# A change to a kernel

A Trainium2 kernel in raw Bass. Each change is traced through the code before it is run; then its result is given, and at the end why.

## The inputs

From the reference program:

~~~python
D_MODEL = 1024
BATCH = 1
SEQ = 512
DEPTH = 2
MLA_HEADS = 8
MLA_NOPE = 64
MLA_ROPE = 32
MLA_V = 64
MLA_Q_RANK = 256
MLA_KV_RANK = 128
ROPE_BASE = 10000.0
Q_BLOCK = 128
POS_MAX_OFFSET = 4096
MLSTM_HEADS = 4
MLSTM_DH = 64
MLSTM_CHUNK = 64
M_INIT = -1e30
SSD_HEADS = 4
SSD_HEADDIM = 64
SSD_GROUPS = 2
SSD_HPG = SSD_HEADS // SSD_GROUPS
SSD_STATE = 128
SSD_CONV = 5
SSD_CHUNK = 128
MLA_OUT = MLA_HEADS * MLA_V
MLSTM_W = MLSTM_HEADS * MLSTM_DH
SSD_INNER = SSD_HEADS * SSD_HEADDIM
MIX_WIDTH = MLA_OUT + MLSTM_W + SSD_INNER
SSD_CONV_DIM = SSD_INNER + 2 * SSD_GROUPS * SSD_STATE
IN_SIZES = (MLA_Q_RANK, MLA_KV_RANK, MLA_ROPE,
            MLSTM_W, MLSTM_W, MLSTM_W, MLSTM_W, 4 * MLSTM_HEADS,
            SSD_INNER, SSD_CONV_DIM, 2 * SSD_HEADS)
IN_WIDTH = sum(IN_SIZES)
N_GROUPS = 4
EXPERTS_PER_GROUP = 4
N_EXPERTS = N_GROUPS * EXPERTS_PER_GROUP
TOP_K = 2
D_EXPERT = 256
DEEPNORM_ALPHA = (2 * DEPTH) ** 0.25
DEEPNORM_BETA = (8 * DEPTH) ** -0.25
def setup_inputs(seed=0):
    out = dict(first_inputs(seed))
    for name, value in second_inputs(seed + 1).items():
        if name != "x":
            out[name + "_2"] = value
    return out
def setup_inputs(seed=0):
    import zlib
    import numpy as np
    out = dict(_drawn_inputs(seed))
    spreads = {}
    factors = {'mla_q_norm': 8.0,
     'mla_kv_norm': 8.0,
     'mlstm_norm': 8.0,
     'ssd_conv_b': 5.749,
     'ssd_d': 8.0,
     'ssd_norm': 6.686,
     'router_group_b': 7.279,
     'router_expert_b': 8.0,
     'norm_mix_w_2': 3.586,
     'gdn_norm_w_2': 17.921,
     'lru_conv_b_2': 8.977,
     'lru_gate_a_b_2': 198.424,
     'lru_gate_x_b_2': 53.082,
     'norm_mlp_w_2': 11.393,
     'final_norm_w_2': 22.054}
    for name, (base, spread) in spreads.items():
        noise = np.random.default_rng([zlib.crc32(name.encode()), seed]).standard_normal(out[name].shape)
        drawn = base * np.exp(spread * noise) if base else spread * noise
        out[name] = __import__('jax').numpy.asarray(drawn.astype(out[name].dtype))
    for name, factor in factors.items():
        out[name] = (out[name] * factor).astype(out[name].dtype)
    return out
~~~

## The kernel

This version passes the check below. Parts that the changes do not touch are left out, as marked.

~~~python
import math
from contextlib import ExitStack, contextmanager
import numpy as np
import concourse.bass as bass
from concourse import mybir
F32 = mybir.dt.float32
F32R = mybir.dt.float32r
I32 = mybir.dt.int32
ALU = mybir.AluOpType
ACT = mybir.ActivationFunctionType
AX = mybir.AxisListType
P = 128
S = 512
NT = S // P
D = 1024
KD = D // P
DEPTH = 2
ALPHA = (2 * DEPTH) ** 0.25
NEG = -1e30
# ... lines 20 to 25 stand in the diff
A_DUP, A_PERM, A_SELR, A_BD, A_N = 0, 64, 192, 704, 832
GR = 40
TERMS = ((0, 0), (0, 1), (1, 0))
class Chain:
    def __init__(self, eng, sem):
        self.eng, self.sem, self.n = eng, sem, 0
    def __call__(self, ins):
        ins.then_inc(self.sem, 1)
        self.n += 1
        self.eng.wait_ge(self.sem, self.n)
@contextmanager
def stage(nc, name, *names):
    with ExitStack() as ctx:
        sems = [ctx.enter_context(nc.semaphore(n)) for n in names]
        with nc.Block(f"{name}_{nc.next_id()}", no_gpsimd_drain=True) as block:
            yield block, sems
        nums = [s.num for s in sems]
        nc.all_engine_barrier(sems_to_clear=range(min(nums), max(nums) + 1))
def rms_parts(act, link, outs, variances, scales, eps, done):
    for out, var, scale in zip(outs, variances, scales):
        link(act.activation(out, var, ACT.Ln, scale=scale, bias=eps))
    for out in outs:
        act.activation(out, out, ACT.Exp, scale=-0.5).then_inc(done, 1)
# ... lines 49 to 52 left out
def constants(nc, m, consts_dram, pos_dram):
    with stage(nc, "constants", "pool_step", "const_in", "pos_in", "dve_step", "angle", "sine", "table", "placed") as (block, sems):
        pool_step, const_in, pos_in, dve_step, angle, sine, table, placed = sems
        @block.sync
        def _(sp):
            sp.dma_start(m.X[:, :, :], m.x_dram.rearrange("(t p) d -> p t d", p=P)).then_inc(const_in, 16)
            sp.dma_start(m.CC[:, :], consts_dram).then_inc(const_in, 16)
            sp.dma_start(m.AUX[:, :], m.d["aux"]).then_inc(const_in, 16)
            sp.wait_ge(const_in, 48)
        @block.gpsimd
        def _(pool):
            link = Chain(pool, pool_step)
            link(pool.memset(m.ident[:, :], 0.0))
            link(pool.affine_select(out=m.ident[:, :], in_=m.ident[:, :], compare_op=ALU.not_equal, fill=1.0,
                                    base=0, pattern=[[-1, P]], channel_multiplier=1))
            link(pool.memset(m.ones[:, :], 1.0))
            link(pool.memset(m.zeros[:, :], 0.0))
            for d, sign in ((0, 1), (1, -1)):
# ... lines 71 to 81 stand in the diff
            dve.wait_ge(pos_in, 16)
            dve.wait_ge(const_in, 48)
            r = slice(64, 128)
# ... lines 85 to 88 left out
            link(dve.tensor_scalar(k, ang, 1.0 / (2 * math.pi), m.CC[r, 1:2], ALU.mult, ALU.add))
# ... lines 90 to 95 left out
            dve.sem_inc(angle, 1)
            dve.wait_ge(sine, 1)
            link(dve.tensor_scalar(m.TAB[r, :], k, m.CC[r, 3:4], None, ALU.mult))
            dve.sem_inc(table, 1)
# ... lines 100 to 102 left out
        def _(pe):
            pe.wait_ge(const_in, 48)
            pe.wait_ge(table, 1)
            pe.matmul(m.ps[0][:, :], m.AUX[64:128, A_PERM:A_PERM + P], m.TAB[64:128, :], start=True, stop=True).then_inc(placed, 1)
        @block.scalar
        def _(act):
            act.dma_start(m.posi[:, :], pos_dram.to_broadcast([P, S])).then_inc(pos_in, 16)
            act.wait_ge(angle, 1)
            act.activation(m.kk[64:128, :], m.ang[64:128, :], ACT.Sin).then_inc(sine, 1)
# ... lines 112 to 114 left out
        def _(sp):
            if params:
                n = params(sp, param_in)
            if loads:
                loads(sp)
            if params:
                sp.wait_ge(param_in, 16 * n)
        @block.tensor
        def _(pe):
            for k in range(KD):
                for t in range(NT):
                    last = pe.transpose(m.ps[k][:, t * P:(t + 1) * P], m.X[:, t, k * P:(k + 1) * P], m.ident[:, :])
                last.then_inc(transposed, 1)
        @block.scalar
        def _(act):
            chunks = range(KD) if XS else range(0, KD, 2)
            for k in chunks:
                act.wait_ge(transposed, k + 1)
                act.copy(XS[:, 0, k, :] if XS else m.XT[:, k, :], m.ps[k][:, :]).then_inc(xt_act, 1)
            act.wait_ge(xt_act, len(chunks))
# ... lines 135 to 146 left out
def in_projection(nc, m, layer, mx, XS, WS):
    names = ("unit_done", "home", "w_high", "w_low", "conv_step", "margins", "conv_done", "silu_done", "act_step", "biased", "abs_ready", "log_ready",
             "gate_step", "max_ready", "rows_ready", "cleared")
    with stage(nc, "in_projection", *names) as (block, sems):
# ... lines 151 to 158 left out
        def _(sp):
            for i in range(4, NB):
                sp.wait_ge(w_low, i - 3)
                sp.dma_start(m.raw[:, i % 4, :], m.d["w_in"][bass.ds(layer, 1), i].rearrange("a p n -> p (a n)")).then_inc(m.raw_in[i % 4], 16)
            sp.wait_ge(w_low, NB)
            sp.dma_start(m.w_mla, m.d["w_mla"][bass.ds(layer, 1)].rearrange("a p n -> p (a n)")).then_inc(m.mla_in, 16)
# ... lines 165 to 203 left out
        def _(act):
            link = Chain(act, act_step)
            for i in range(NB):
# ... lines 207 to 210 left out
                if i == 2:
# ... lines 212 to 217 left out
                    act.sem_inc(biased, 1)
# ... lines 219 to 235 left out
        def _(dve):
            link = Chain(dve, conv_step)
            gate = Chain(dve, gate_step)
            def convolve(c):
# ... lines 240 to 246 left out
                dve.sem_inc(conv_done, 1)
# ... lines 248 to 256 left out
            for c in range(6):
# ... lines 258 to 267 left out
                if c == 5:
# ... lines 269 to 277 left out
                    dve.tensor_tensor(mx.EM[R, :], CS, mx.NM[R, :], ALU.add).then_inc(max_ready, 1)
                    gate(dve.tensor_scalar(mx.NM[R, :], mx.NM[R, :], -1.0, None, ALU.mult))
                    dve.sem_inc(rows_ready, 1)
# ... lines 281 to 315 left out
def mla(nc, m, layer, mx, a):
# ... lines 317 to 320 left out
    with stage(nc, "mla", *names) as (block, sems):
# ... lines 322 to 328 left out
        def _(sp):
            sp.dma_start(m.gate_dram, mx.NM[0:GR, :]).then_inc(rows_out, 16)
            sp.wait_ge(rows_out, 16)
            for q in range(2):
                sp.dma_start(m.raw[:, 2 + q, :], m.d["w_out"][bass.ds(layer, 1), q].rearrange("a p n -> p (a n)")).then_inc(m.out_in, 16)
# ... lines 334 to 456 left out
def scans(nc, m, mx, g):
# ... lines 458 to 465 left out
    with stage(nc, "scans", *names) as (block, sems):
# ... lines 467 to 479 left out
        def _(sp):
            for s in range(NS):
                if s >= 4:
                    sp.wait_ge(decay, 4 * (s - 3))
                sp.dma_start(g.ROW[:, s % 4, :], m.gate_dram[row_of[s]:row_of[s] + 1, :].to_broadcast([P, S])).then_inc(row_in[s % 4], 16)
# ... lines 485 to 507 left out
        def _(pe):
            def base(b, j):
# ... lines 510 to 528 left out
            def y_sum(c):
# ... lines 530 to 532 left out
                pe.matmul((A, B)[c][:, :], m.ones[:, :], g.YQ[:, c, :], start=True, stop=True).then_inc(y_sums, 1)
# ... lines 534 to 566 left out
        def _(act):
            def number_home(s):
                kind, h, d, b = streams[s]
# ... lines 570 to 607 left out
        def _(dve):
            link = Chain(dve, dve_step)
            def denominators(s):
                kind, h, d, b = streams[s]
# ... lines 612 to 615 left out
                else:
                    dve.wait_ge(den_home, s - 1)
                    dve.tensor_tensor(g.DEN[rows, :], g.DEN[rows, :], m.ps[6 + d][rows, :], ALU.add).then_inc(den_home, 1)
# ... lines 619 to 683 left out
def norm_stage(nc, m, ln, layer, XS, WS):
    names = ("rows_in", "raw_in", "w_high", "w_low", "xt_high", "xt_low", "tile_done", "dve_step", "var_ready", "inv_ready", "scaled", "pool_step")
    with stage(nc, "norm_stage", *names) as (block, sems):
        rows_in, raw_in, w_high, w_low, xt_high, xt_low, tile_done, dve_step, var_ready, inv_ready, scaled, pool_step = sems
# ... lines 688 to 690 left out
        def _(sp):
            if XS:
                for q in (2, 3):
                    sp.dma_start(m.raw[:, q - 2, :], m.d["w_out"][bass.ds(layer, 1), q].rearrange("a p n -> p (a n)")).then_inc(raw_in, 16)
                    sp.wait_ge(raw_in, 16 * (q - 1))
            sp.dma_start(ln.GB[:, :], m.d["rows"][bass.ds(layer, 1), at:at + 2 * D].to_broadcast([P, 2 * D])).then_inc(rows_in, 16)
            sp.wait_ge(rows_in, 16)
# ... lines 698 to 714 left out
        def _(dve):
# ... lines 716 to 720 left out
            for n, tiles in enumerate(groups):
# ... lines 722 to 729 left out
                dve.sem_inc(var_ready, 1)
# ... lines 731 to 733 left out
                for t in tiles:
# ... lines 735 to 738 left out
                    dve.sem_inc(scaled, 1)
# ... lines 740 to 756 left out
        def _(pool):
            link = Chain(pool, pool_step)
# ... lines 759 to 761 left out
                    pool.tensor_tensor(WS[:, q, 1, :], m.raw[:, (q + 2) % 4, :], WS[:, q, 0, :].bitcast(F32), ALU.subtract).then_inc(w_low, 1)
            pool.wait_ge(rows_in, 16)
            for t in range(NT):
# ... lines 765 to 777 stand in the diff
        @block.tensor
        def _(pe):
            for t in range(NT):
                for k in range(KD):
# ... lines 782 to 787 stand in the diff
            def wide(x, n=4):
                return x.rearrange("p (t a) -> p t a", a=1).to_broadcast([P, NT, n])
            def first_max(hot, top, x):
                link(dve.reduce_max(top, x, AX.X))
                link(dve.tensor_tensor(hot, x, wide(top), ALU.is_equal))
                link(dve.tensor_tensor(hot, hot, m.CC[:, 4:8].rearrange("p (a n) -> p a n", a=1).to_broadcast([P, NT, 4]), ALU.mult))
                link(dve.reduce_max(r.t1[:, :], hot, AX.X))
                link(dve.tensor_tensor(hot, hot, wide(r.t1[:, :]), ALU.is_equal))
            lg = r.LG
            dve.wait_ge(logits_done, 1)
# ... lines 798 to 801 left out
            for g in range(NGR):
                hot = r.hg[:, :, g:g + 1].to_broadcast([P, NT, 4])
                part = lg[:, :, 4 + 4 * g:8 + 4 * g]
                if g == 0:
                    link(dve.tensor_tensor(r.el[:, :, :], part, hot, ALU.mult))
                else:
                    link(dve.tensor_tensor(r.h2[:, :, :], part, hot, ALU.mult))
                    link(dve.tensor_tensor(r.el[:, :, :], r.el[:, :, :], r.h2[:, :, :], ALU.add))
            first_max(r.h1[:, :, :], r.m1[:, :], r.el[:, :, :])
            link(dve.scalar_tensor_tensor(out=r.el[:, :, :], in0=r.h1[:, :, :], scalar=NEG, in1=r.el[:, :, :], op0=ALU.mult, op1=ALU.add))
            first_max(r.h2[:, :, :], r.m2[:, :], r.el[:, :, :])
# ... lines 813 to 820 stand in the diff
            link(dve.tensor_tensor(r.gm[:, :], r.gm[:, :], r.m1[:, :], ALU.mult))
# ... lines 822 to 891 stand in the diff
                    sp.wait_ge(gate_up, e - 3)
                sp.dma_start(r.GU[b], m.d["w_exp"][bass.ds(layer, 1), e, :, 0:GU].rearrange("a p n -> p (a n)")).then_inc(gu_in[b], 16)
                if e >= 4:
                    sp.wait_ge(down, 2 * (e - 3))
                sp.dma_start(r.DN[:, b, :], m.d["w_exp"][bass.ds(layer, 1), e, :, GU:].rearrange("a p n -> p (a n)")).then_inc(dn_in[b], 16)
# ... lines 897 to 913 stand in the diff
            for e in range(NE):
                if e + 3 < NE:
                    gather(e + 3)
                scatter(e)
            for b in range(2):
                pool.wait_ge(ye_out[b], 16 * (NE // 2))
            pool.dma_reset(range(xe_in0.num, ye_out1.num + 1))
        @block.tensor
        def _(pe):
            def rows_t(e):
                pe.wait_ge(xe_in[e % 2], 16 * (e // 2 + 1))
                if e:
                    pe.wait_ge(xe_act, e)
                    pe.wait_ge(xe_dve, e)
                for half in range(2):
                    for k in range(4):
                        last = pe.transpose(m.ps[half][:, k * P:(k + 1) * P], r.XE[:, e % 2, (4 * half + k) * P:(4 * half + k + 1) * P], m.ident[:, :])
                    last.then_inc(row_t, 1)
            def gate_up_of(e):
                pe.wait_ge(gu_in[e % 4], 16 * (e // 4 + 1))
                pe.wait_ge(xe_act, e + 1)
                pe.wait_ge(xe_dve, e + 1)
# ... lines 936 to 948 left out
            def down_of(e):
                pe.wait_ge(dn_in[e % 4], 16 * (e // 4 + 1))
                pe.wait_ge(ht_home, e + 1)
                for half in range(2):
                    if e:
                        pe.wait_ge((ye_act, ye_dve)[half], e)
                    for f in range(2):
# ... lines 956 to 965 stand in the diff
                    rows_t(e + 2)
                hidden_t(e)
            down_of(NE - 1)
        @block.scalar
        def _(act):
            def rows_home(e):
                act.wait_ge(row_t, 2 * e + 1)
                if e >= 4:
                    act.wait_ge(gate_up, e - 3)
                act.copy(m.XT[:, 0:4, e % 4 * P:(e % 4 + 1) * P], m.ps[0][:, :].rearrange("p (k n) -> p k n", k=4)).then_inc(xe_act, 1)
# ... lines 976 to 997 left out
        def _(dve):
            def rows_home(e):
                dve.wait_ge(row_t, 2 * e + 2)
                if e >= 4:
                    dve.wait_ge(gate_up, e - 3)
                dve.tensor_copy(m.XT[:, 4:8, e % 4 * P:(e % 4 + 1) * P], m.ps[1][:, :].rearrange("p (k n) -> p k n", k=4)).then_inc(xe_dve, 1)
            def out_home(e):
                dve.wait_ge(down, 2 * e + 2)
# ... lines 1006 to 1023 stand in the diff
        rows_in, mix_in0, mix_in1, mix_in2, mix_in3, dve_step, var_ready, inv_ready, scaled, pool_step = sems
        mix_in = (mix_in0, mix_in1, mix_in2, mix_in3)
        at = R_L2
        @block.sync
        def _(sp):
            for t in range(NT):
                sp.dma_start(r.MIX[:, t, :], m.mixed_dram.rearrange("(s c) d -> s (c d)", c=2)[t * P:(t + 1) * P, :]).then_inc(mix_in[t], 16)
                if t == 0:
                    sp.dma_start(ln.GB[:, :], m.d["rows"][bass.ds(layer, 1), at:at + 2 * D].to_broadcast([P, 2 * D])).then_inc(rows_in, 16)
            for t in range(NT):
                sp.wait_ge(mix_in[t], 16)
            sp.wait_ge(rows_in, 16)
        @block.vector
        def _(dve):
            link = Chain(dve, dve_step)
            def normed(t):
# ... lines 1040 to 1045 left out
                dve.sem_inc(scaled, 1)
            for t in range(NT):
# ... lines 1048 to 1053 left out
                dve.sem_inc(var_ready, 1)
# ... lines 1055 to 1058 left out
        def _(act):
            for t in range(NT):
                act.wait_ge(var_ready, t + 1)
                act.activation(ln.IV[:, t:t + 1], ln.MV[:, t, 1:2], ACT.Sqrt, bias=1e-5 / ALPHA ** 2).then_inc(inv_ready, 1)
        @block.gpsimd
        def _(pool):
            link = Chain(pool, pool_step)
            pool.wait_ge(rows_in, 16)
            for t in range(NT):
                pool.wait_ge(scaled, t + 1)
                link(pool.tensor_tensor(m.X[:, t, :], m.X[:, t, :], ln.GB[:, D:2 * D], ALU.add))
# ... lines 1070 to 1072 left out
def rms_transpose(nc, m, n, XS, gain, extra=None):
    names = ("squared", "inv", "act_step", "dve_step", "normed", "transposed", "xt_act", "xt_dve", "param_in")
    with stage(nc, "rms_transpose", *names) as (block, (squared, inv, act_step, dve_step, normed, transposed, xt_act, xt_dve, param_in)):
        @block.sync
        def _(sp):
            if extra:
                sp.wait_ge(param_in, 16 * extra(sp, param_in))
        @block.scalar
        def _(act):
            for t in range(NT):
                act.activation(n.XN[:, t, :], m.X[:, t, :], ACT.Square, accum_out=n.SS[:, t:t + 1]).then_inc(act_step, 1)
# ... lines 1084 to 1106 left out
        def _(pe):
            for k in range(KD):
                for t in range(NT):
                    if k == 0:
                        pe.wait_ge(normed, t + 1)
                    last = pe.matmul(m.ps[k][:, t * P:(t + 1) * P], m.X[:, t, k * P:(k + 1) * P], n.DG[:, t, :], start=True, stop=True)
                last.then_inc(transposed, 1)
def in_projection_2(nc, m, b, q):
    names = ("unit_done", "home_act", "home_dve", "w_high", "w_low", "conv_step", "conv_done", "margins",
             "silu_done", "raw0", "raw1", "raw2", "raw3")
    with stage(nc, "in_projection_2", *names) as (block, (unit_done, home_act, home_dve, w_high, w_low, conv_step, conv_done, margins, silu_done, *raw)):
# ... lines 1118 to 1123 left out
        def _(sp):
            for i in range(NB):
                if i >= 4:
                    sp.wait_ge(w_low, i - 3)
                src = m.d["w_in_2"][i] if i < NB - 1 else m.d["w_gates_2"]
                sp.dma_start(q.ring[:, i % 4, 0:sizes[i]], src).then_inc(raw[i % 4], 16)
# ... lines 1130 to 1164 left out
        def _(dve):
            link = Chain(dve, conv_step)
            for u in range(NU):
# ... lines 1168 to 1170 left out
                for c in (u - 1, u) if u % 2 and u < 12 else ():
# ... lines 1172 to 1181 left out
                    dve.sem_inc(conv_done, 1)
            dve.wait_ge(home_dve, NU // 2)
        @block.gpsimd
        def _(pool):
            pool.memset(q.QB[:, :, 0:3], 0.0).then_inc(margins, 1)
            pool.memset(b.LX[:, :, 0:3], 0.0)
            for i in range(NB):
                n = sizes[i]
                pool.wait_ge(w_high, i + 1)
                pool.tensor_tensor(q.WS[:, i % 2, 1, 0:n], q.ring[:, i % 4, 0:n], q.WS[:, i % 2, 0, 0:n].bitcast(F32), ALU.subtract).then_inc(w_low, 1)
def gdn_prepare(nc, m, b, q):
    names = ("act_step", "dve_step", "squares", "sums", "logs", "inv", "biased", "abs_ready", "log_ready",
             "rows_a", "rows_b", "rows_c", "rows_t")
    with stage(nc, "gdn_prepare", *names) as (block, sems):
        act_step, dve_step, squares, sums, logs, inv, biased, abs_ready, log_ready, rows_a, rows_b, rows_c, rows_t = sems
        R = slice(0, GH)
        @block.vector
        def _(dve):
# ... lines 1200 to 1220 left out
            dve.sem_inc(rows_a, 1)
# ... lines 1222 to 1225 left out
            dve.sem_inc(rows_c, 1)
# ... lines 1227 to 1235 left out
        def _(act):
# ... lines 1237 to 1241 left out
            act.sem_inc(biased, 1)
# ... lines 1243 to 1248 left out
            act.sem_inc(rows_b, 1)
# ... lines 1250 to 1256 left out
        def _(pe):
            for c in range(6):
                pe.wait_ge(squares, c + 1)
                pe.matmul(m.ps[c][:, :], m.ones[:, :], q.SQ[:, c % 2, :], start=True, stop=True).then_inc(sums, 1)
# ... lines 1261 to 1266 left out
            for c in (6, 7):
                pe.wait_ge(squares, c + 1)
                pe.matmul(m.ps[c][:, :], m.ones[:, :], q.SQ[:, c % 2, :], start=True, stop=True).then_inc(sums, 1)
def gdn_matrices(nc, m, b, w):
    names = ("dve_step", "nat_done", "nat_home", "row_done", "row_used", "masked", "decay", "tri_done", "tri_home", "ready")
    with stage(nc, "gdn_matrices", *names) as (block, sems):
        dve_step, nat_done, nat_home, row_done, row_used, masked, decay, tri_done, tri_home, ready = sems
        rows = [b.GC, b.BT, b.EG]
        @block.sync
        def _(sp):
            sp.dma_start(w.LM[:, :, :], m.d["level_masks"]).then_inc(ready, 16)
            sp.wait_ge(ready, 16)
# ... lines 1279 to 1339 left out
        def _(act):
            for h in range(GH):
                act.wait_ge(row_used, 3 * h + 1)
                for c in range(NT):
                    act.activation(w.E[:, c, h, :], w.RM[:, h, c * P:(c + 1) * P], ACT.Exp, bias=b.GN[:, c * GH + h:c * GH + h + 1]).then_inc(decay, 1)
# ... lines 1345 to 1349 left out
        def _(act):
            for h in range(GH):
                act.activation(b.Z[:, h, :], b.Z[:, h, :], ACT.Silu).then_inc(gates_done, 1)
            for c in range(4):
                act.activation(b.LG[:, c, :], b.LG[:, c, :], ACT.Gelu_apprx_tanh).then_inc(gates_done, 1)
            act.wait_ge(gates_done, GH + 4)
# ... lines 1356 to 1398 left out
        w_done, w_home, v_done, v_home, o_done, o_home, s_done, s_home, dve_step = sems
# ... lines 1400 to 1457 left out
        act_step, dve_step, squares, sums, inv = sems
# ... lines 1459 to 1469 left out
        def _(pe):
            for h in range(GH):
                pe.wait_ge(squares, h + 1)
                pe.matmul(m.ps[h][:, :], m.ones[:, :], w.KB[:, h, :], start=True, stop=True).then_inc(sums, 1)
        @block.scalar
        def _(act):
            for h in range(GH):
                act.wait_ge(sums, h + 1)
                act.activation(w.QE[:, h, :], m.ps[h][:, :], ACT.Ln, scale=1.0 / GD, bias=1e-6).then_inc(act_step, 1)
            for h in range(GH):
                act.wait_ge(act_step, h + 1)
                act.activation(w.QE[:, h, :], w.QE[:, h, :], ACT.Exp, scale=-0.5).then_inc(inv, 1)
# ... lines 1482 to 1484 left out
        act_step, dve_step, gate_w_in, gates_done, gates_home, decay_arg, decay_done, root_arg, root_done = sems
        @block.sync
        def _(sp):
            sp.dma_start(u.WA[:, :, :], m.d["lru_w"]).then_inc(gate_w_in, 16)
            sp.wait_ge(gate_w_in, 16)
# ... lines 1490 to 1541 left out
def out_projection_2(nc, m, f):
    names = ("raw_in", "w_high", "w_low", "xt_high", "xt_low", "block_done", "tile_done", "summed")
    with stage(nc, "out_projection_2", *names) as (block, (raw_in, w_high, w_low, xt_high, xt_low, block_done, tile_done, summed)):
        @block.sync
        def _(sp):
            for q in range(4):
                sp.dma_start(f.ring[:, q, :], m.d["w_out_2"][q]).then_inc(raw_in, 16)
                sp.wait_ge(raw_in, 16 * (q + 1))
# ... lines 1550 to 1579 left out
        def _(pool):
            for q in range(4):
                pool.wait_ge(w_high, q + 1)
                pool.tensor_tensor(f.WS[:, q % 2, 1, :], f.ring[:, q, :], f.WS[:, q % 2, 0, :].bitcast(F32), ALU.subtract).then_inc(w_low, 1)
        @block.vector
        def _(dve):
# ... lines 1586 to 1588 left out
            for v in range(2 * NT):
# ... lines 1590 to 1592 left out
                dve.tensor_tensor(m.X[:, t, cols], m.X[:, t, cols], m.ps[v][:, :], ALU.add).then_inc(summed, 1)
            dve.wait_ge(summed, 2 * NT)
def feed_forward(nc, m, f):
    names = ("raw0", "raw1", "raw2", "raw3", "w_high", "w_low", "block_done", "unit_done", "tile_done", "relu_done", "squared", "u_high", "u_low", "summed")
    QB = 8
    with stage(nc, "feed_forward", *names) as (block, sems):
        raw, (w_high, w_low, block_done, unit_done, tile_done, relu_done, squared, u_high, u_low, summed) = sems[:4], sems[4:]
        @block.sync
        def _(sp):
            with sp.Fori(0, 4) as part:
                for q in range(QB):
                    sp.wait_ge(w_low, part * QB + q + 1)
                    src = m.d["w_ff1"] if q < 4 else m.d["w_ff2"]
                    sp.dma_start(f.ring[:, q % 4, :], src[bass.ds(part * 4 + q % 4, 1)].rearrange("a p n -> p (a n)")).then_inc(raw[q % 4], 16)
        @block.scalar
        def _(act):
            act.sem_inc(block_done, 1)
            act.sem_inc(tile_done, 8)
# ... lines 1611 to 1621 left out
        def _(pool):
            pool.sem_inc(w_low, 4)
            with pool.Fori(0, 4) as part:
                for q in range(QB):
                    pool.wait_ge(w_high, part * QB + q + 1)
                    pool.tensor_tensor(f.WS[:, q % 2, 1, :], f.ring[:, q % 4, :], f.WS[:, q % 2, 0, :].bitcast(F32), ALU.subtract).then_inc(w_low, 1)
# ... lines 1628 to 1670 left out
        def _(dve):
            dve.sem_inc(summed, 8)
            with dve.Fori(0, 2) as two:
                for a in range(2):
# ... lines 1675 to 1686 left out
                    for v in range(8):
# ... lines 1688 to 1690 left out
                        dve.tensor_tensor(m.X[:, t, cols], m.X[:, t, cols], m.ps[(mine if half else other) + t][:, :], ALU.add).then_inc(summed, 1)
            dve.wait_ge(summed, 40)
def final_norm(nc, m, n, out):
    names = ("row_in", "act_step", "inv", "dve_step", "finished", "out_done")
    with stage(nc, "final_norm", *names) as (block, (row_in, act_step, inv, dve_step, finished, out_done)):
        @block.sync
        def _(sp):
            sp.dma_start(n.FN[:, :], m.d["final_norm"].to_broadcast([P, D])).then_inc(row_in, 16)
            for t in range(NT):
                sp.wait_ge(finished, t + 1)
                sp.dma_start(out.rearrange("(t p) d -> t p d", p=P)[t], m.X[:, t, :]).then_inc(out_done, 16)
            sp.wait_ge(out_done, 16 * NT)
        @block.scalar
        def _(act):
            for t in range(NT):
                act.activation(n.XN[:, t, :], m.X[:, t, :], ACT.Square, accum_out=n.SS[:, t:t + 1]).then_inc(act_step, 1)
            act.wait_ge(act_step, NT)
            act.activation(n.SS[:, :], n.SS[:, :], ACT.Sqrt, scale=1.0 / D, bias=1e-6).then_inc(inv, 1)
# ... lines 1709 to 1719 left out
def sb(nc, ctx, name, *shape):
    return ctx.enter_context(nc.sbuf_tensor(f"{name}_{nc.next_id()}", list(shape), F32))
def sbr(nc, ctx, name, *shape):
    return ctx.enter_context(nc.sbuf_tensor(f"{name}_{nc.next_id()}", list(shape), F32R))
def build(nc, d, out):
    with ExitStack() as ctx:
        m = Bag()
        m.X = sb(nc, ctx, "X", P, NT, D)
        m.XT = sb(nc, ctx, "XT", P, KD, S)
        m.ident = sb(nc, ctx, "ident", P, P)
        m.ones = sb(nc, ctx, "ones", P, P)
        m.zeros = sb(nc, ctx, "zeros", P, S)
        m.mask = sb(nc, ctx, "mask", P, 2, P)
        m.TRI = sb(nc, ctx, "TRI", P, P)
        m.IOTA = sb(nc, ctx, "IOTA", P, P)
# ... lines 1735 to 1737 left out
        m.CC = sb(nc, ctx, "CC", P, 8)
        m.CP = sb(nc, ctx, "CP", P, K_N)
        m.RP = sb(nc, ctx, "RP", P, 20)
# ... lines 1741 to 1747 stand in the diff
        m.ps = [ctx.enter_context(nc.psum_tensor(f"bank{i}", [P, S], F32)) for i in range(8)]
        m.raw_in = [ctx.enter_context(nc.semaphore(f"raw_in{i}")) for i in range(4)]
# ... lines 1750 to 1757 stand in the diff
                m.posi = c0.enter_context(nc.sbuf_tensor("posi", [P, S], I32))
                constants(nc, m, d["consts"], d["positions"])
            m.raw = sb(nc, c1, "raw", P, 4, KD * 256)
            m.w_mla = m.raw[:, 0:2, :].rearrange("p a n -> p (a n)")[:, 0:3072]
            with nc.Fori(0, DEPTH) as layer:
                one = bass.ds(layer, 1)
# ... lines 1764 to 1766 left out
                def layer_params(sp, sem):
                    sp.dma_start(m.CP[:, 0:C_N], d["cols"][one].rearrange("a p n -> p (a n)")).then_inc(sem, 16)
                    sp.dma_start(m.RP[:, :], d["rows"][one, R_RB:R_RB + 20].to_broadcast([P, 20])).then_inc(sem, 16)
# ... lines 1770 to 1821 left out
                with ExitStack() as c2:
# ... lines 1823 to 1832 left out
                    with ExitStack() as c3:
                        r = Bag()
                        r.LG = sb(nc, c3, "LG", P, NT, 20)
                        r.hg = sb(nc, c3, "hg", P, NT, 4)
                        r.h1 = sb(nc, c3, "h1", P, NT, 4)
                        r.h2 = sb(nc, c3, "h2", P, NT, 4)
                        r.e4 = sb(nc, c3, "e4", P, NT, 4)
                        r.el = sb(nc, c3, "el", P, NT, 4)
                        r.gm = sb(nc, c3, "gm", P, NT)
                        r.m1 = sb(nc, c3, "m1", P, NT)
                        r.m2 = sb(nc, c3, "m2", P, NT)
                        r.t1 = sb(nc, c3, "t1", P, NT)
# ... lines 1845 to 1854 stand in the diff
                            r.DN = sb(nc, c4, "DN", P, 4, 2 * D)
                            r.YE = sb(nc, c4, "YE", P, 2, D)
                            r.H = sb(nc, c4, "H", P, 2, FE)
# ... lines 1858 to 1868 stand in the diff
                nums = [s.num for s in (*m.raw_in, m.mla_in, m.out_in)]
                nc.all_engine_barrier(sems_to_clear=range(min(nums), max(nums) + 1))
        with ExitStack() as c1:
            b = Bag()
            b.Z = sb(nc, c1, "Z", P, 4, S)
            b.LG = sb(nc, c1, "LG", P, 4, S)
            b.LX = sb(nc, c1, "LX", P, 4, S + 3)
# ... lines 1876 to 1925 left out
                w.S = sb(nc, c2, "S", P, GH, P)
# ... lines 1927 to 2082 left out
~~~

## The check

Each version is built for the chip and then run in the instruction-level simulator with its race detector on. The run must end, and the outputs must be finite and agree with the reference within bounds. A version can fail by a data race, a semaphore race, a deadlock, NaN or inf, wrong values, a read of memory that it has not written, or a refusal by the build. The simulator fills memory that was never written with NaN and refuses most reads of bytes that still belong to an earlier tile. The race detector takes semaphore waits and drains, with what follows from them, as order. Queue order serves between TensorE's matmuls and transposes, except in the row-tile case below; on another engine it does not order a compute instruction's write after an earlier compute instruction's read, whatever the distance. It also counts as data races, when nothing orders them, two engines on one PSUM bank and 32-partition quadrant, reads included; two matmuls from different row tiles of one tiling mode into one bank and quadrant; and two Pool instructions in which different Q7 cores both read or both write the same 16 partitions, the cores being counted from each operand's start partition. A wait on an engine's compute instruction covers its earlier compute instructions. Most reads of SBUF or PSUM bytes last written under another tensor's name are refused, padding included.

## Change 1, to the kernel above

~~~diff
--- before.py
+++ after.py
@@ -20,6 +20,7 @@
 HEADS, NOPE, ROPE, VD = 8, 64, 32, 64
 SCALE = (NOPE + ROPE) ** -0.5
 NE, FE = 16, 256
+CHOSEN, NOWHERE = 10000, 4096
 NGR = 4
 C_QN, C_KVN, C_CW, C_CB, C_DS, C_SN, C_SGN, C_SB, C_AL, C_IB, C_MN, C_N = 0, 2, 3, 33, 39, 41, 43, 44, 45, 46, 47, 49
 R_RB, R_L1, R_L2, R_N = 0, 20, 20 + 2 * D, 20 + 4 * D
@@ -71,11 +72,9 @@
                 link(pool.affine_select(out=m.mask[:, d, :], in_=m.zeros[:, 0:P], compare_op=ALU.is_ge, fill=NEG, base=0,
                                         pattern=[[sign, P]], channel_multiplier=-sign))
             link(pool.affine_select(out=m.TRI[:, :], in_=m.ones[:, :], compare_op=ALU.is_gt, fill=0.0, base=0, pattern=[[1, P]], channel_multiplier=-1))
-            link(pool.iota(m.IOTA[:, :], pattern=[[1, P]], base=0, channel_multiplier=0, allow_small_or_imprecise_dtypes=True))
-            link(pool.memset(m.EMPTY[:, :], 1.0))
+            link(pool.iota(m.IOTA[:, :], pattern=[[1, P]], base=-CHOSEN, channel_multiplier=0, allow_small_or_imprecise_dtypes=True))
             for c in range(2):
-                link(pool.iota(m.TOK[:, c, :, :], pattern=[[P, NT], [0, 16]], base=0, channel_multiplier=1))
-                link(pool.iota(m.TOK[:, c, :, 1:2], pattern=[[2 * P, NT], [0, 1]], base=c, channel_multiplier=2))
+                link(pool.iota(m.TOK[:, c, :], pattern=[[(c + 1) * P, NT]], base=-NOWHERE, channel_multiplier=c + 1, allow_small_or_imprecise_dtypes=True))
         @block.vector
         def _(dve):
             link = Chain(dve, dve_step)
@@ -765,13 +764,13 @@
                 pool.wait_ge(scaled, t + 1)
                 link(pool.tensor_tensor(m.X[:, t, :], m.X[:, t, :], ln.GB[:, D:2 * D], ALU.add))
 def router(nc, m, r):
-    with stage(nc, "router", "logits_done", "dve_step", "exp_in", "exp_done", "copied") as (block, (logits_done, dve_step, exp_in, exp_done, copied)):
+    names = ("logits_done", "dve_step", "hot_ready", "rank_done", "total_done", "exp_in", "exp_done", "copied")
+    with stage(nc, "router", *names) as (block, (logits_done, dve_step, hot_ready, rank_done, total_done, exp_in, exp_done, copied)):
         @block.sync
         def _(sp):
             for t in range(NT):
                 sp.dma_start(m.rows_dram[t * P:(t + 1) * P, :], m.X[:, t, :]).then_inc(copied, 16)
-                sp.dma_start(m.slot_dram[t * P:(t + 1) * P, :], m.EMPTY[:, :].bitcast(I32)).then_inc(copied, 16)
-            sp.wait_ge(copied, 32 * NT)
+            sp.wait_ge(copied, 16 * NT)
         @block.gpsimd
         def _(pool):
             pool.memset(r.XE[:, :, :], 0.0)
@@ -782,6 +781,15 @@
                     last = pe.matmul(m.ps[0][:, t * 20:(t + 1) * 20], m.XT[:, k, t * P:(t + 1) * P], m.WR[:, k, :],
                                      start=(k == 0), stop=(k == KD - 1))
             last.then_inc(logits_done, 1)
+            pe.wait_ge(hot_ready, 1)
+            for t in range(NT):
+                last = pe.matmul(m.ps[1][:, 0:NE], m.ones[:, :], r.OH[:, t, :], start=(t == 0), stop=(t == NT - 1))
+            last.then_inc(total_done, 1)
+            for t in range(NT):
+                for u in range(t):
+                    pe.matmul(m.ps[2][:, t * NE:(t + 1) * NE], m.ones[:, :], r.OH[:, u, :], start=(u == 0), stop=False)
+                last = pe.matmul(m.ps[2][:, t * NE:(t + 1) * NE], m.TRI[:, :], r.OH[:, t, :], start=(t == 0), stop=True)
+            last.then_inc(rank_done, 1)
         @block.vector
         def _(dve):
             link = Chain(dve, dve_step)
@@ -813,8 +821,16 @@
             link(dve.tensor_tensor(r.m2[:, :], r.m2[:, :], r.m1[:, :], ALU.subtract))
             dve.sem_inc(exp_in, 1)
             link(dve.tensor_tensor(r.el[:, :, :], r.h1[:, :, :], r.h2[:, :, :], ALU.add))
-            for g in range(NGR):
-                link(dve.tensor_tensor(r.OH[:, :, 4 * g:4 * g + 4], r.el[:, :, :], r.hg[:, :, g:g + 1].to_broadcast([P, NT, 4]), ALU.mult))
+            hot_group = r.hg[:, :, :].rearrange("p t (g a) -> p t g a", a=1).to_broadcast([P, NT, NGR, 4])
+            def every_group(x):
+                return x.rearrange("p t (a j) -> p t a j", a=1).to_broadcast([P, NT, NGR, 4])
+            def by_group(x):
+                return x.rearrange("p t (g j) -> p t g j", g=NGR)
+            link(dve.tensor_tensor(by_group(r.OH[:, :, :]), every_group(r.el[:, :, :]), hot_group, ALU.mult))
+            dve.sem_inc(hot_ready, 1)
+            link(dve.tensor_tensor(by_group(r.SEC[:, :, :]), every_group(r.h2[:, :, :]), hot_group, ALU.mult))
+            link(dve.tensor_copy(r.VAL[:, :, :, 0], m.TOK[:, 0, :].rearrange("p (t a) -> p t a", a=1).to_broadcast([P, NT, NE])))
+            link(dve.tensor_tensor(r.VAL[:, :, :, 1], m.TOK[:, 1, :].rearrange("p (t a) -> p t a", a=1).to_broadcast([P, NT, NE]), r.SEC[:, :, :], ALU.add))
             dve.wait_ge(exp_done, 2)
             link(dve.reduce_sum(r.gm[:, :], r.e4[:, :, :], AX.X))
             link(dve.tensor_scalar(r.m1[:, :], r.m2[:, :], 1.0, None, ALU.add))
@@ -822,70 +838,33 @@
             link(dve.reciprocal(r.gm[:, :], r.gm[:, :]))
             link(dve.tensor_scalar(r.gm[:, :], r.gm[:, :], 1.0 / ALPHA, None, ALU.mult))
             link(dve.tensor_tensor(r.m2[:, :], r.gm[:, :], r.m2[:, :], ALU.mult))
+            dve.wait_ge(total_done, 1)
+            link(dve.reduce_max(r.NP[:, 0:1], m.ps[1][:, 0:NE], AX.X))
+            link(dve.tensor_scalar(r.NP[:, 1:2], r.NP[:, 0:1], 128.0, 1.0, ALU.is_gt, ALU.add))
+            for n in (256.0, 384.0):
+                link(dve.tensor_scalar(r.NP[:, 2:3], r.NP[:, 0:1], n, None, ALU.is_gt))
+                link(dve.tensor_tensor(r.NP[:, 1:2], r.NP[:, 1:2], r.NP[:, 2:3], ALU.add))
+            link(dve.tensor_copy(r.NPI[:, :], r.NP[:, 1:2]))
+            dve.wait_ge(rank_done, 1)
+            rank = m.ps[2][:, 0:NT * NE].rearrange("p (t e) -> p t e", t=NT)
+            link(dve.scalar_tensor_tensor(out=r.POS[:, :, :], in0=r.OH[:, :, :], scalar=-float(CHOSEN), in1=rank, op0=ALU.mult, op1=ALU.add))
         @block.scalar
         def _(act):
             act.wait_ge(exp_in, 1)
             act.activation(r.e4[:, :, :], r.e4[:, :, :], ACT.Exp).then_inc(exp_done, 1)
             act.activation(r.m2[:, :], r.m2[:, :], ACT.Exp).then_inc(exp_done, 1)
             act.wait_ge(exp_done, 2)
-def dispatch(nc, m, r):
-    names = ("pe_rank", "pe_total", "dve_step", "slots_ready") + tuple(f"slots_out{n}" for n in range(2 * NT))
-    with stage(nc, "dispatch", *names) as (block, (pe_rank, pe_total, dve_step, slots_ready, *slots_out)):
-        @block.tensor
-        def _(pe):
-            for t in range(NT):
-                for u in range(t):
-                    pe.matmul(m.ps[0][:, t * NE:(t + 1) * NE], m.ones[:, :], r.OH[:, u, :], start=(u == 0), stop=False)
-                last = pe.matmul(m.ps[0][:, t * NE:(t + 1) * NE], m.TRI[:, :], r.OH[:, t, :], start=(t == 0), stop=True)
-            last.then_inc(pe_rank, 1)
-            for t in range(NT):
-                last = pe.matmul(m.ps[1][:, 0:NE], m.ones[:, :], r.OH[:, t, :], start=(t == 0), stop=(t == NT - 1))
-            last.then_inc(pe_total, 1)
-        @block.vector
-        def _(dve):
-            link = Chain(dve, dve_step)
-            hot_group = r.hg[:, :, :].rearrange("p t (g a) -> p t g a", a=1).to_broadcast([P, NT, NGR, 4])
-            rank = m.ps[0][:, 0:NT * NE].rearrange("p (t e) -> p t e", t=NT)
-            dve.wait_ge(pe_rank, 1)
-            link(dve.scalar_tensor_tensor(out=r.POS[:, :, :], in0=rank, scalar=float(NE), in1=m.IOTA[:, 0:NE].rearrange("p (a e) -> p a e", a=1).to_broadcast([P, NT, NE]),
-                                          op0=ALU.mult, op1=ALU.add))
-            link(dve.tensor_tensor(r.POS[:, :, :].rearrange("p t (g j) -> p t g j", g=NGR), r.POS[:, :, :].rearrange("p t (g j) -> p t g j", g=NGR), hot_group, ALU.mult))
-            link(dve.reduce_sum(r.el[:, :, :], r.POS[:, :, :].rearrange("p t (g j) -> p t j g", g=NGR), AX.X))
-            for c, hot in enumerate((r.h1, r.h2)):
-                link(dve.tensor_tensor(r.e4[:, :, :], r.el[:, :, :], hot[:, :, :], ALU.mult))
-                link(dve.reduce_sum(r.t1[:, :], r.e4[:, :, :], AX.X))
-                dve.tensor_copy(r.SLOT[:, c, :], r.t1[:, :]).then_inc(slots_ready, 1)
-                dve.wait_ge(slots_ready, c + 1)
-            dve.wait_ge(pe_total, 1)
-            link(dve.reduce_max(r.NP[:, 0:1], m.ps[1][:, 0:NE], AX.X))
-            link(dve.tensor_scalar(r.NP[:, 1:2], r.NP[:, 0:1], 128.0, 1.0, ALU.is_gt, ALU.add))
-            for n in (256.0, 384.0):
-                link(dve.tensor_scalar(r.NP[:, 2:3], r.NP[:, 0:1], n, None, ALU.is_gt))
-                link(dve.tensor_tensor(r.NP[:, 1:2], r.NP[:, 1:2], r.NP[:, 2:3], ALU.add))
-            link(dve.tensor_copy(r.NPI[:, :], r.NP[:, 1:2]))
-        @block.gpsimd
-        def _(pool):
-            slots = m.slot_dram.rearrange("s (e w) -> (s e) w", w=16)
-            for c in range(2):
-                pool.wait_ge(slots_ready, c + 1)
-                for t in range(NT):
-                    pool.indirect_dma_start(out=slots, out_offset=bass.IndirectOffsetOnAxis(ap=r.SLOT[:, c, t:t + 1], axis=0),
-                                            in_=m.TOK[:, c, t, :], in_offset=None, bounds_check=S * NE - 1, oob_is_err=False).then_inc(slots_out[c * NT + t], 16)
-            for done in slots_out:
-                pool.wait_ge(done, 16)
-            pool.dma_reset(range(slots_out[0].num, slots_out[-1].num + 1))
-def experts(nc, m, r, layer, turn):
-    names = ("table_in", "xe_in0", "xe_in1", "ye_out0", "ye_out1", "gu_in0", "gu_in1", "gu_in2", "gu_in3", "dn_in0", "dn_in1", "dn_in2", "dn_in3", "row_t", "xe_act", "xe_dve",
+def experts(nc, m, r, layer):
+    names = ("hot_row", "table_done", "indexed", "dve_step", "xe_in0", "xe_in1", "ye_out0", "ye_out1", "gu_in0", "gu_in1", "gu_in2", "gu_in3", "dn_in0", "dn_in1", "dn_in2", "dn_in3", "row_t", "xe_act", "xe_dve",
              "gate_up", "silu_done", "hidden", "ht_done", "ht_home", "down", "ye_act", "ye_dve")
     with stage(nc, "experts", *names) as (block, sems):
-        table_in, xe_in0, xe_in1, ye_out0, ye_out1, gu_in0, gu_in1, gu_in2, gu_in3, dn_in0, dn_in1, dn_in2, dn_in3, row_t, xe_act, xe_dve, \
+        hot_row, table_done, indexed, dve_step, xe_in0, xe_in1, ye_out0, ye_out1, gu_in0, gu_in1, gu_in2, gu_in3, dn_in0, dn_in1, dn_in2, dn_in3, row_t, xe_act, xe_dve, \
             gate_up, silu_done, hidden, ht_done, ht_home, down, ye_act, ye_dve = sems
         xe_in, ye_out = (xe_in0, xe_in1), (ye_out0, ye_out1)
         gu_in, dn_in = (gu_in0, gu_in1, gu_in2, gu_in3), (dn_in0, dn_in1, dn_in2, dn_in3)
         GU = KD * S
         @block.sync
         def _(sp):
-            sp.dma_start(r.TB[:, :], m.slot_dram[bass.ds(turn * P, P), :]).then_inc(table_in, 16)
             for e in range(NE):
                 b = e % 4
                 if e >= 4:
@@ -897,17 +876,17 @@
         @block.gpsimd
         def _(pool):
             def gather(e):
+                pool.wait_ge(indexed, e + 1)
                 if e >= 2:
                     pool.wait_ge(row_t, 2 * (e - 1))
                 pool.indirect_dma_start(out=r.XE[:, e % 2, :], out_offset=None, in_=m.rows_dram,
-                                        in_offset=bass.IndirectOffsetOnAxis(ap=r.TB[:, 16 * e:16 * e + 1], axis=0),
+                                        in_offset=bass.IndirectOffsetOnAxis(ap=r.TB[:, e, 0:1], axis=0),
                                         bounds_check=S - 1, oob_is_err=False).then_inc(xe_in[e % 2], 16)
             def scatter(e):
                 pool.wait_ge(ye_act, e + 1)
                 pool.wait_ge(ye_dve, e + 1)
-                pool.indirect_dma_start(out=m.mixed_dram, out_offset=bass.IndirectOffsetOnAxis(ap=r.TB[:, 16 * e + 1:16 * e + 2], axis=0),
+                pool.indirect_dma_start(out=m.mixed_dram, out_offset=bass.IndirectOffsetOnAxis(ap=r.TB[:, e, 1:2], axis=0),
                                         in_=r.YE[:, e % 2, :], in_offset=None, bounds_check=2 * S - 1, oob_is_err=False).then_inc(ye_out[e % 2], 16)
-            pool.wait_ge(table_in, 16)
             gather(0)
             gather(1)
             gather(2)
@@ -956,10 +935,19 @@
                         at = f * D + half * S
                         last = pe.matmul(m.ps[5 + half][:, :], r.HT[:, e % 2, f * P:(f + 1) * P], r.DN[:, e % 4, at:at + S], start=(f == 0), stop=(f == 1))
                     last.then_inc(down, 1)
+            def table_of(e):
+                for t in range(NT):
+                    pe.wait_ge(hot_row, e * NT + t + 1)
+                    last = pe.matmul(m.ps[7][:, 2 * e:2 * e + 2], r.HOT[:, e % 2, t, :], r.VAL[:, t, e, :], start=(t == 0), stop=(t == NT - 1))
+                last.then_inc(table_done, 1)
+            for e in range(3):
+                table_of(e)
             rows_t(0)
             rows_t(1)
             for e in range(NE):
                 gate_up_of(e)
+                if e + 3 < NE:
+                    table_of(e + 3)
                 if e:
                     down_of(e - 1)
                 if e + 2 < NE:
@@ -1006,18 +994,39 @@
                 if e >= 2:
                     dve.wait_ge(ye_out[e % 2], 16 * (e // 2))
                 dve.tensor_copy(r.YE[:, e % 2, S:2 * S], m.ps[6][:, :]).then_inc(ye_dve, 1)
+            def hot_rows(e):
+                if e >= 2:
+                    dve.wait_ge(table_done, e - 1)
+                for t in range(NT):
+                    dve.tensor_scalar(r.HOT[:, e % 2, t, :], m.IOTA[:, :], r.POS[:, t, e:e + 1], None, ALU.is_equal).then_inc(hot_row, 1)
+            def index(e):
+                dve.wait_ge(table_done, e + 1)
+                dve.tensor_scalar(r.TB[:, e, :], m.ps[7][:, 2 * e:2 * e + 2], float(NOWHERE), None, ALU.add).then_inc(indexed, 1)
+            hot_rows(0)
+            hot_rows(1)
+            index(0)
+            hot_rows(2)
+            index(1)
+            index(2)
             rows_home(0)
             rows_home(1)
             for e in range(NE):
+                if e + 3 < NE:
+                    hot_rows(e + 3)
                 dve.wait_ge(silu_done, e + 1)
                 if e >= 2:
                     dve.wait_ge(ht_done, e - 1)
                 dve.tensor_tensor(r.H[:, e % 2, :], m.ps[2 + e % 2][:, FE:2 * FE], r.SG[:, e % 2, :], ALU.mult).then_inc(hidden, 1)
+                if e + 3 < NE:
+                    index(e + 3)
                 if e:
                     out_home(e - 1)
                 if e + 2 < NE:
                     rows_home(e + 2)
             out_home(NE - 1)
+            dve.wait_ge(hot_row, NE * NT)
+            dve.tensor_scalar(r.POS[:, :, :], r.POS[:, :, :], -float(P), None, ALU.add).then_inc(dve_step, 1)
+            dve.wait_ge(dve_step, 1)
 def combine_norm(nc, m, ln, r, layer):
     names = ("rows_in", "mix_in0", "mix_in1", "mix_in2", "mix_in3", "dve_step", "var_ready", "inv_ready", "scaled", "pool_step")
     with stage(nc, "combine_norm", *names) as (block, sems):
@@ -1741,7 +1750,6 @@
         m.WR = sb(nc, ctx, "WR", P, KD, 20)
         m.rows_dram = nc.dram_tensor("x_rows", (S, D), F32, kind="Internal").ap()
         m.gate_dram = nc.dram_tensor("gate_rows", (GR, S), F32, kind="Internal").ap()
-        m.slot_dram = nc.dram_tensor("slot_rows", (S, NE * 16), I32, kind="Internal").ap()
         m.mixed_dram = nc.dram_tensor("mixed_rows", (2 * S, D), F32, kind="Internal").ap()
         m.d = d
         m.x_dram = d["x"]
@@ -1750,8 +1758,7 @@
         m.mla_in = ctx.enter_context(nc.semaphore("mla_in"))
         m.out_in = ctx.enter_context(nc.semaphore("out_in"))
         with ExitStack() as c1:
-            m.EMPTY = sb(nc, c1, "EMPTY", P, 256)
-            m.TOK = c1.enter_context(nc.sbuf_tensor("TOK", [P, 2, NT, 16], I32))
+            m.TOK = sb(nc, c1, "TOK", P, 2, NT)
             with ExitStack() as c0:
                 m.ang = sb(nc, c0, "ang", P, S)
                 m.kk = sb(nc, c0, "kk", P, S)
@@ -1845,10 +1852,12 @@
                         r.OH = sb(nc, c3, "OH", P, NT, NE)
                         r.XE = sb(nc, c3, "XE", P, 2, D)
                         r.POS = sb(nc, c3, "POS", P, NT, NE)
-                        r.SLOT = c3.enter_context(nc.sbuf_tensor("slots", [P, 2, NT], I32))
+                        r.SEC = sb(nc, c3, "SEC", P, NT, NE)
+                        r.VAL = sbr(nc, c3, "VAL", P, NT, NE, 2)
+                        r.HOT = sbr(nc, c3, "HOT", P, 2, NT, P)
                         r.NP = sb(nc, c3, "NP", P, 3)
                         r.NPI = c3.enter_context(nc.sbuf_tensor("passes", [P, 1], I32))
-                        r.TB = c3.enter_context(nc.sbuf_tensor("table", [P, NE * 16], I32))
+                        r.TB = c3.enter_context(nc.sbuf_tensor("table", [P, NE, 2], I32))
                         with ExitStack() as c4:
                             late = sb(nc, c4, "GU", P, 2, KD * S)
                             r.GU = [m.raw[:, 2 * n:2 * n + 2, :].rearrange("p a n -> p (a n)") for n in range(2)] + [late[:, n, :] for n in range(2)]
@@ -1858,11 +1867,10 @@
                             r.HT = sb(nc, c4, "HT", P, 2, 2 * P)
                             r.SG = sb(nc, c4, "SG", P, 2, FE)
                             router(nc, m, r)
-                            dispatch(nc, m, r)
                             passes = nc.values_load(r.NPI[0:1, 0:1], min_val=1, max_val=4,
                                                     skip_runtime_bounds_check_because="it is one plus three comparisons' results")
-                            with nc.Fori(0, passes) as turn:
-                                experts(nc, m, r, layer, turn)
+                            with nc.Fori(0, passes):
+                                experts(nc, m, r, layer)
                         with ExitStack() as c4:
                             r.MIX = sb(nc, c4, "MIX", P, NT, 2 * D)
                             combine_norm(nc, m, ln, r, layer)
~~~

### Trace

1. The hunks in order.
- Constants: `CHOSEN, NOWHERE = 10000, 4096`.
- `constants`: IOTA gets base -10000, `m.EMPTY` goes, and TOK becomes fp32 `[P, 2, NT]` with base -4096.
- `router` names and sync: `hot_ready`, `rank_done` and `total_done` are new, and `copied` ends at 64 without the slot table.
- `router` PE: totals into bank 1, ranks into bank 2.
- `router` DVE: OH in one instruction, then SEC, VAL, NP/NPI and POS.
- `dispatch` goes, with its `slots_out` semaphores and `slot_dram`.
- `experts`: `hot_row`, `table_done`, `indexed` and `dve_step` are new. Pool waits on `indexed` instead of `table_in`, and its offsets come from `r.TB[:, e, 0:1]` and `r.TB[:, e, 1:2]`.
- `experts` PE: `table_of` into bank 7, columns 2e to 2e+1.
- `experts` DVE: `hot_rows`, `index`, and a final shift of POS by -128.
- Allocations: SEC, VAL (f32r), HOT (f32r) and TB `[P, 16, 2]`; EMPTY and slots go.
- The loop over passes no longer passes `turn`.

2. Arithmetic of the constants. TOK c=0 holds 128t + p - 4096, and c=1 holds 256t + 2p - 4096. VAL column 1 adds SEC, 1 for the second choice, which matches the old `base=c`. An unfilled slot sums to 0 and `index` adds 4096, beyond `bounds_check=S - 1` and `2 * S - 1`, so it is skipped. A filled slot gives tok or 2 tok + choice. Magnitudes in column 1 run from 3073 to 4096, so at most 12 significant bits are needed. The Trainium skill does not say how many bits f32r keeps, so this stays an open but modest risk.

3. Does POS select the right slot? A chosen pair has rank - 10000, and IOTA spans -10000 to -9873, so equality holds exactly for ranks 0 to 127. An unchosen pair has rank 0 to 511, which never equals a negative number. The last DVE line subtracts 128, so pass 2 matches ranks 128 to 255. Ranks already used fall below -10000 and match nothing. All of these are exact in fp32, which closes the value question.

4. Router PE and DVE. The totals wait for `hot_ready`, which `sem_inc` raises after the linked write of OH. DVE reads bank 1 after `total_done`, while PE may already be writing bank 2, another bank. DVE reads bank 2 after `rank_done`, PE's last instruction there. In bank 2 each t's group finishes before the next group's `start=True`, so cleared bits harm no open sum. SEC, VAL, POS and NPI are all written here under their own names before `experts` or `values_load`. `link` covers each DVE dependency. POS takes one PSUM input (`rank`) and one SBUF input, which is legal.

5. HOT reuse. `hot_rows(2)` waits `table_done >= 1`, the end of `table_of(0)`, the last reader of slot 0. `hot_rows(3)` waits for 2, and `hot_rows(15)` waits for 14, the end of `table_of(13)`. Each reuse of a slot is ordered. PE reads slot e%2 tile t after `hot_row >= 4e + t + 1`, the count that exactly this write raises.

6. Is there a deadlock? DVE issues rows 0 and 1, `index(0)`, rows 2, `index(1)`, `index(2)`. PE issues tables 0, 1, 2 and then `rows_t(0)`. Nothing there waits forwards. In trip e=0, DVE does `hot_rows(3)` (table_done 2 is already met) before waiting for silu. PE does `gate_up_of(0)` and then `table_of(3)`, needing hot_row 16, already given. DVE's `index(3)` needs table_done 4, which follows. Pool's `gather(3)` needs indexed 4 and row_t 4, and `rows_t(3)` comes in PE trip 1. A middle trip, e=6, has rows and table 9 in the same order. Trip 12 handles 15 and later trips add none. `hot_row` ends at 64, so the final wait is met. No cycle appears in the printed lines.

7. Bank 7 between PE and DVE. Can `index(e)` read it while PE writes the next table? The Trainium skill's PSUM page says that TensorE writing and VectorE reading one bank and quadrant at once collide, even at disjoint columns. All 128 partitions are used here, so every quadrant is shared.
In a steady trip, take `index(3)` against `table_of(4)`. PE needs `hot_row >= 17`, raised by `hot_rows(4)`, which DVE issues after `index(3)`. A wait on that engine's instruction covers its earlier ones, so the read is ordered first. The same holds for `index(14)` and `table_of(15)` in trips 11 and 12.

8. The prologue has another order:
`hot_rows(0)`, `hot_rows(1)`, `index(0)`, `hot_rows(2)`, `index(1)`, `index(2)`.
`index(0)` waits `table_done >= 1` and reads `m.ps[7][:, 0:2]`. `table_of(1)` writes `m.ps[7][:, 2:4]` after waits for `hot_row` 5, 6, 7 and 8. Those four increments come from `hot_rows(1)`, issued before `index(0)`. Nothing that PE waits on follows `index(0)`, and `index(0)` waits for nothing later than the end of `table_of(0)`. So the read and the four matmuls of `table_of(1)` are unordered.
Could another wait supply the order? `table_of` waits only on `hot_row`, and `indexed` is waited on only by Pool in the printed prologue. PE runs tables 0, 1 and 2 back to back, and its next wait of another kind comes in `rows_t(0)`. No edge exists.

9. The second pair. `index(1)` waits `table_done >= 2`. `table_of(2)` waits for hot_row 9 to 12, raised by `hot_rows(2)`, which precedes `index(1)`. This is unordered in the same way. `index(0)` against `table_of(2)` is ordered, because `hot_rows(2)` follows `index(0)`. `index(2)` against `table_of(3)` is ordered too, since `hot_rows(3)` follows it.

10. The other new accesses. TB is written per e and read by Pool after `indexed >= e + 1`. Rewriting it in the next pass comes after Pool's `ye_out` waits and the stage's barrier. The POS shift waits for `hot_row` 64, covering its earlier scalar reads, and `dve_step` covers the write. XE is cleared in `router` before the barrier. Lines 936 to 948 are left out, so whether bank 7 has another user in `experts` is not visible.

11. Operands and space. `index` reads PSUM fp32 and writes int32 in SBUF, and `hot_rows` takes a fp32 `[P, 1]` scalar: both fit VectorE. Growth is 4096 + 512 + 256 bytes, less 896 for TB, 32 for slots, 1024 for EMPTY and 480 for TOK, so 2432 bytes net per partition. The full total cannot be formed.

12. Weighing. Values, waits and slot reuse hold in the printed lines, apart from the unproved f32r width. The first fault met is in the prologue of `experts`: the DVE read in `index(0)` and the PE writes of `table_of(1)` share bank 7 in every quadrant without an order, and `index(1)` against `table_of(2)` repeats it. It lacks an edge on every schedule. The forecast is a PSUM bank race.

Verdict before the run: it fails with a data race (chance of passing: 6 in 100).

### Result

The version failed with a data race.

~~~text
PsumBankConflict: PSUM bank conflict (core 0): DVE READ(bank7) and the earlier PE WRITE(bank7) both use PSUM bank 7, partitions 0-31, and nothing orders them: the earlier instruction is PE instruction #1271 and engine DVE is only synchronized with PE instructions through #1269.
Prior Instruction I-4308 :  PE Matmult wait:S[hot_row]>=6 out=[dt.float32@bank7_set+2:[[512, 128], [1, 2]]] in=[dt.float32r@VAL_3717_set+34:[[128, 128], [1, 2]], dt.float32r@HOT_3718_set+640:[[1024, 128], [1, 128]]] start_tensor_calc=False stop_tensor_calc=False tile_size=(128, 128) tile_position=(0, 0) 
Current Instruction I-5173 : DVE TensorScalarPtr wait:S[table_done]>=1 out=[dt.int32@table_set:[[32, 128], [1, 2]]] in=[dt.float32@bank7_set:[[512, 128], [1, 2]], 4096] op0=AluOpType.add reverse0=False op1=AluOpType.bypass reverse1=False apply_transpose=False is_tensor_scalar_addr=False is_scalar_tensor_tensor=False is_tensor_tensor_scan=False negate_second_output=False  update:S[indexed]++1
~~~

## Trying a fix

Steps 8 and 9 found it. PE #1271, waiting `hot_row` >= 6 and writing `bank7_set+2`, belongs to `table_of(1)`; the DVE read waiting `table_done` >= 1 is `index(0)`, ordered only through #1269. A wait on `indexed` inside `table_of` supplies every missing edge.

~~~diff
--- before.py
+++ after.py
@@ -937,4 +937,6 @@
                     last.then_inc(down, 1)
             def table_of(e):
+                if e:
+                    pe.wait_ge(indexed, e)
                 for t in range(NT):
                     pe.wait_ge(hot_row, e * NT + t + 1)
~~~

`table_of(e)` now starts after `index(e - 1)`, which needs only `table_done` >= e, so no cycle forms: DVE reaches `index(0)` and `index(1)` without later PE work, and trip e needs an index issued in trip e - 1. Each further increment of `indexed` follows the PE wait through `table_done`. No space is added. The remaining risks are another use of bank 7 in left-out lines 936 to 948, the f32r width and the space total; they look small. Chance of passing: 87 in 100.

The patched version passed the check.

The run confirms that the wait removes the race and closes no cycle; the patched version was not run on a chip. It cures the fault, giving up the overlap of tables 1 and 2 with the preceding `index`. "trip e needs an index issued in trip e - 1" is false for trip 0, which needs the prologue's `index(2)`. Issuing `index(0)` before `hot_rows(1)` and `index(1)` before `hot_rows(2)` would also do.

## Why change 1 failed

Disjoint columns do not separate the two engines: the rule works by bank and 32-partition quadrant, as the check's text and the Trainium skill's PSUM page have it. Before the change there was no such pair, because `r.TB` came from `m.slot_dram` by a DMA and Pool waited for `table_in`.

A chip would be exposed too. By the PSUM page, a TensorE write and a VectorE read that overlap there raise `PSUM_COLLISION`, and the read mostly returns wrong data, here row indices; not run on a chip.

The trace in hindsight. Step 8 decided it, and step 9 holds as well: its second pair is real by the code but not named by the message, and the patched version orders it through `indexed` 2. The f32r width left open in step 2 and the unseen lines 936 to 948 in step 10, on another user of bank 7, are settled for the simulator only, by the pass.

To carry over. When several small results share one PSUM bank and quadrant and another engine reads them, check that each read and the matmuls of every later result are ordered, by a wait on either side, in the prologue as well as in the steady loop, since a prologue that issues producers earlier can lose the order the loop gives.
